# A change to a kernel

A Trainium2 kernel in Tile. Each change is traced through the code before it is run; then its result is given, and at the end why.

## The inputs

From the reference program:

~~~python
D_MODEL = 1024
BATCH = 1
SEQ = 1024
DEPTH = 2
DEC_BATCH = 8
DEC_SEQ = 1
PAST_LEN = 2048
PAGE_SIZE = 128
HEAD_DIM = 64
DILATED_GROUPS = ((128, 1), (512, 4), (2048, 16))
N_DIL = len(DILATED_GROUPS)
HEADS_PER_GROUP = 4
ATT_QKV = N_DIL * HEADS_PER_GROUP * HEAD_DIM
ATT_OUT = HEADS_PER_GROUP * HEAD_DIM
CONV_DIM = D_MODEL - ATT_OUT
CONV_WIDTH = 31
D_IN = 3 * ATT_QKV + 2 * CONV_DIM
D_FF = 4 * D_MODEL
ROT_DIM = HEAD_DIM // 4
ROPE_THETA = 500000.0
BLK = 128
ATT_SCALE = HEAD_DIM ** -0.5
RMS_EPS = 1e-6
LN_EPS = 1e-5
NEG_INF = -1e30
kernel_name = "hybrid_dilated_attn_conformer_decoder_step"
_drawn_inputs = setup_inputs
def setup_inputs(seed: int = 0) -> dict:
    key = jax.random.key(seed)
    ks = jax.random.split(key, 20)
    f32 = jnp.float32
    def nrm(k, shape, scale):
        return jax.random.normal(k, shape, f32) * scale
    def kv_shape(w):
        return (DEPTH, DEC_BATCH, 2, min(w, PAST_LEN), HEADS_PER_GROUP, HEAD_DIM)
    return {
        "x_prompt": nrm(ks[0], (BATCH, SEQ, D_MODEL), 1.0),
        "x_sample": nrm(ks[1], (DEC_BATCH, DEC_SEQ, D_MODEL), 1.0),
        "cache_kv_w128": nrm(ks[2], kv_shape(DILATED_GROUPS[0][0]), 1.0),
        "cache_kv_w512": nrm(ks[3], kv_shape(DILATED_GROUPS[1][0]), 1.0),
        "cache_kv_w2048": nrm(ks[4], kv_shape(DILATED_GROUPS[2][0]), 1.0),
        "state_conv": nrm(ks[5], (DEPTH, DEC_BATCH, CONV_WIDTH - 1, CONV_DIM), 0.5),
        "w_in": nrm(ks[6], (DEPTH, D_MODEL, D_IN), D_MODEL ** -0.5),
        "w_o": nrm(ks[7], (DEPTH, D_MODEL, D_MODEL), D_MODEL ** -0.5),
        "conv_w": nrm(ks[8], (DEPTH, CONV_WIDTH, CONV_DIM), CONV_WIDTH ** -0.5),
        "conv_b": nrm(ks[9], (DEPTH, CONV_DIM), 0.02),
        "conv_ln_g": 1.0 + nrm(ks[10], (DEPTH, CONV_DIM), 0.02),
        "conv_ln_b": nrm(ks[11], (DEPTH, CONV_DIM), 0.02),
        "norm_mix": 1.0 + nrm(ks[12], (DEPTH, D_MODEL), 0.02),
        "norm_ffn": 1.0 + nrm(ks[13], (DEPTH, D_MODEL), 0.02),
        "w_up": nrm(ks[14], (DEPTH, D_MODEL, D_FF), D_MODEL ** -0.5),
        "w_down": nrm(ks[15], (DEPTH, D_FF, D_MODEL), D_FF ** -0.5),
        "norm_final": 1.0 + nrm(ks[16], (D_MODEL,), 0.02),
    }
def setup_inputs(seed=0):
    import zlib
    import numpy as np
    out = dict(_drawn_inputs(seed))
    spreads = {}
    factors = {'conv_ln_g': 3.756, 'conv_ln_b': 4.519, 'norm_final': 8.102, 'norm_ffn': 4.282}
    for name, (base, spread) in spreads.items():
        noise = np.random.default_rng([zlib.crc32(name.encode()), seed]).standard_normal(out[name].shape)
        drawn = base * np.exp(spread * noise) if base else spread * noise
        out[name] = jnp.asarray(drawn.astype(out[name].dtype))
    for name, factor in factors.items():
        out[name] = (out[name] * factor).astype(out[name].dtype)
    return out
~~~

## The kernel

This version passes the check below. Parts that the changes do not touch are left out, as marked.

~~~python
from contextlib import ExitStack, contextmanager, nullcontext
import concourse.bass as bass
import concourse.tile as tile
from concourse import mybir
from concourse._compat import with_exitstack
F32 = mybir.dt.float32
F32R = mybir.dt.float32r
AF = mybir.ActivationFunctionType
ALU = mybir.AluOpType
AX = mybir.AxisListType
PSUM = bass.MemoryType.PSUM
DRAM = bass.MemoryType.DRAM
P = 128
D = 1024
KD = D // P
SEQ = 1024
NB = 8
TOK = SEQ + NB
DEPTH = 2
HD = 64
GROUPS = ((128, 1), (512, 4), (2048, 16))
CD = 768
NCT = CD // P
# ... lines 24 to 26 left out
ASCALE = HD ** -0.5
BANKS = {'mm': 2, 'sc': 2, 'tr': 2, 'pv': 1, 'ln': 1}
# ... lines 29 to 32 left out
PIECE_SOON = 2000
NORM_LATER = 0
QCHUNKS = ((0, 512), (512, 256), (768, 264))
CHUNKS = ((0, 384), (384, 384), (768, 264))
NORM_ROUNDS = tuple((c,) for c in CHUNKS)
LN_ROUNDS = (CHUNKS,)
TH = TOK // 2
TQ = TH // 2
HALVES = ((0, TH), (TH, TH))
QUARTERS = tuple((TQ * i, TQ) for i in range(4))
PRODUCTS = (("a12", "b21"), ("a11", "b11"), ("s2", "t2"), ("s1", "t1"), ("s3", "t3"), ("s4", "b22"), ("a22", "t4"))
LAST = (("a11", "b11"), ("s2", "t2"), ("s1", "t1"), ("s3", "t3"), ("s4", "b22"), ("a22", "t4"), ("a12", "b21"))
GROUP_SOON = 420
# ... lines 46 to 51 stand in the diff
    if u[0] == "g":
        return (2304 + P * u[1], 3072 + P * u[1])
    if u[0] == "v":
        return (1536 + 256 * u[1], 1664 + 256 * u[1])
    return (256 * u[1] + P * u[2], 768 + 256 * u[1] + P * u[2])
NPIECE = len(UNITS) * 4 + 16 + (DFF // FCH) * 16
@with_exitstack
def tile_hybrid_decoder_step(
    ctx: ExitStack,
    tc: tile.TileContext,
    xT: bass.AP,
    caches,
    stateT: bass.AP,
# ... lines 65 to 78 left out
):
    nc = tc.nc
    const = ctx.enter_context(tc.tile_pool(name="const", bufs=1))
    wp = ctx.enter_context(tc.tile_pool(name="wp", bufs=1))
    xs = ctx.enter_context(tc.tile_pool(name="xs", bufs=1))
    tp = ctx.enter_context(tc.tile_pool(name="tp", bufs=1))
    dp = ctx.enter_context(tc.tile_pool(name="dp", bufs=1, space=DRAM))
    state = {"piece": 0, "next": 0, "bank": 0, "norm": 1, "lent": []}
    def open_banks(name):
        state["scope"] = ExitStack()
        state["ps"] = state["scope"].enter_context(tc.tile_pool(name=name, bufs=1, space=PSUM, reuse_waits="tile"))
        for tag in ("sc", "mm", "tr", "pv", "ln"):
            bank(tag, f"first_{tag}{name}")
    def ps_mm(name):
        if state["lent"]:
            return bank(state["lent"].pop(0), name)
        return bank("mm", name)
    def bank(tag, name):
        return state["ps"].tile([P, 512], F32, tag=tag, name=name, bufs=BANKS[tag])
    open_banks("ps0")
    banks = ("mm", "sc", "tr", "mm", "sc", "tr", "pv")
    def ps_any(name):
        state["bank"] += 1
        return bank(banks[state["bank"] % 7], name)
    def ps_x(name):
        return bank("ln", name)
    def ps_n(name):
        state["norm"] += 1
        return bank(("ln", "tr")[state["norm"] % 2], name)
    def ps_s(name):
        return state["ps"].tile([P, 2, 256], F32, tag="sc", name=name, bufs=2)
    def ps_t(name):
        return state["ps"].tile([P, 4, P], F32, tag="tr", name=name, bufs=2)
    def ps_o(name):
        return state["ps"].tile([P, 4, P], F32, tag="pv", name=name, bufs=1)
    NC_L = 34
    prm = const.tile([P, DEPTH * NC_L + 8], F32, name="prm")
# ... lines 116 to 126 left out
    spread = const.tile([P, 4, P], F32, name="spread")
    nc.gpsimd.memset(spread, 0.0)
    for q in range(4):
        nc.gpsimd.memset(spread[32 * q:32 * q + 32, q, :], 1.0 / 32)
    copies = []
    @contextmanager
    def later(off):
        tc.cur_priority += off
        yield
        tc.cur_priority -= off
# ... lines 137 to 142 left out
        raw = pool.tile([P, 2, 256], F32, tag=tag, name=f"raw{i}", bufs=bufs)
# ... lines 144 to 150 left out
        hi = wp.tile([P, 2, 256], F32R, tag="whi", name=f"whi{name}", bufs=5)
# ... lines 152 to 161 left out
    def ws_job(out, pieces, f, xh, xl, lo, n):
        nk = 2 * len(pieces)
        for k in range(nk):
            wh, wl = pieces[k // 2]
# ... lines 166 to 170 left out
    for l in range(DEPTH):
        for b in range(NB):
            for kv in range(2):
                for g, (win, _) in enumerate(GROUPS):
# ... lines 175 to 177 left out
                    parts = max(1, win // 512)
# ... lines 179 to 185 left out
    class InOrder:
        def __init__(self):
            self.last = None
        def __call__(self, emit):
            with tc.issue_after(self.last.ins) if self.last else nullcontext():
                self.last = emit()
# ... lines 192 to 194 left out
    def big(name, dt=F32):
        return tp.tile([P, TOK], dt, tag="big", name=name, bufs=3)
    def act(k, name):
        return tp.tile([P, TOK], F32, tag="act", name=name, bufs=NCT) if k < NCT else big(name)
    def spare(name):
        return tp.tile([P, TOK], F32, tag="out", name=name, bufs=2)
    def norm_split(xk, gcol, nm, by_chunks=False):
        xh, xl, acc = [], [], None
# ... lines 203 to 212 left out
                acc = tp.tile([P, TOK], F32, tag="acc", name=f"acc{nm}", bufs=1)
# ... lines 214 to 226 left out
    def rstd_from(acc, n, eps, nm, tmp, rounds, bank_of=ps_x, more=()):
        r = tmp(f"rq{nm}")
        parts = (acc, *more)
# ... lines 230 to 252 left out
    def quarter_sums(p, sq, first=True, last=True):
        m = TH // 4
        for q in range(4):
            state["sum"] = nc.tensor.matmul(p[32 * q:32 * q + 32, 0:m], ones[:, 0:32], sq[:, m * q:m * q + m], start=first, stop=last,
                                            tile_position=(0, 32 * q), skip_group_check=True)
    def rstd_sums(acc, a, nm, p, more=()):
        parts = (acc[:, a:a + TH], *more)
# ... lines 260 to 275 left out
                state["sum"] = nc.tensor.matmul(b[:, m * q:m * q + m], spread[:, 2 * c + q, :], y, start=True, stop=True)
# ... lines 277 to 283 left out
    def layer(l, x_dram, xin, last):
        nm = f"L{l}"
        xh, xl, rstd, norm_rest = xin
        with ExitStack() as pa:
            ap_ = pa.enter_context(tc.tile_pool(name=f"A{l}", bufs=1, reuse_waits="tile"))
# ... lines 289 to 315 left out
            srow = ap_.tile([P, 3, 32], F32, tag="srow", name=f"srow{nm}")
# ... lines 317 to 438 left out
            def spread_q(p, zq):
                for b0 in range(0, NB, 4):
                    kc = ap_.tile([P, 4, P], F32, tag="kvc", name=f"kq{nm}_{p}{b0}", bufs=2)
# ... lines 442 to 445 left out
                    qb = ps_x(f"qb{nm}_{p}{b0}")
# ... lines 447 to 451 left out
            def qk_unit(g, p, pieces):
# ... lines 453 to 468 left out
                nc.vector.tensor_reduce(snew[:, 2 * p:2 * p + 2, g], prod.rearrange("p (h d) -> p h d", d=HD),
                                        axis=AX.X, op=ALU.add)
                kT = ap_.tile([P, 8, P], F32, tag="kT", name=f"kT{nm}_{g}{p}", bufs=2)
                qT = []
                for half in range(2):
# ... lines 474 to 493 left out
                    nc.scalar.activation(q, tq, AF.Copy, scale=-ASCALE)
# ... lines 495 to 497 left out
            def attend(g, p, qT, kT):
                if g not in stat:
                    stat[g] = ap_.tile([P, 8, 8], F32, tag="stat", name=f"stat{nm}_{g}", bufs=2)
                o_t = spare(f"O{nm}_{g}{p}")
                O = o_t[:, 0:SEQ]
                for half in range(2):
                    po = ps_o(f"po{nm}_{g}{p}{half}")
                    for n0 in range(4 * half, 4 * half + 4, 2):
                        tiles = []
                        sh = [ps_s(f"s{nm}_{g}{p}{n0}{h}") for h in range(2)]
                        for i in range(2):
# ... lines 509 to 511 left out
                            for h in range(2):
                                hs = slice(HD * h, HD * h + HD)
# ... lines 514 to 516 left out
                        for i, (n, blocks, w) in enumerate(tiles):
# ... lines 518 to 520 left out
                            for h in range(2):
                                c = 2 * p + h
                                nc.vector.tensor_tensor_reduce(
                                    out=sm[:, h, :w], in0=sh[h][:, i, :w], in1=mk, scale=1.0, scalar=3.0e38,
                                    op0=ALU.add, op1=ALU.min, accum_out=stat[g][:, n, c:c + 1])
                                nc.scalar.activation(sm[:, h, :w], sm[:, h, :w], AF.Exp, bias=stat[g][:, n, c:c + 1], scale=-1.0,
                                                     accum_out=stat[g][:, n, 4 + c:5 + c])
                        for sm, (n, blocks, w) in zip(sms, tiles):
# ... lines 529 to 535 left out
                            for h in range(2):
                                for b in range(nbk):
                                    v = vt[g][blocks[b]]
                                    nc.tensor.matmul(po[HD * h:HD * h + HD, n - 4 * half, :],
                                                     v[:, P * p + HD * h:P * p + HD * h + HD],
# ... lines 541 to 557 left out
                    sd = dp.tile([SEQ, 8], F32, tag=f"sd{g}", name=f"sd{nm}_{g}", bufs=1)
                    for n in range(8):
                        if g == 1:
                            nc.gpsimd.dma_start(sd.rearrange("(b i q) s -> q b i s", b=2, q=4)[n // 2, n % 2],
                                                stat[g][:, n, :])
                        else:
                            nc.gpsimd.dma_start(sd.rearrange("(c r) s -> r c s", r=16)[2 * n:2 * n + 2], stat[g][:, n, :])
                    nc.gpsimd.dma_start(mst[:, g - 1], sd.rearrange("(n p) s -> p n s", p=P))
            def sample_scores(g):
                dil = GROUPS[g][1]
                for b in range(0, NB, 2):
                    kc = ap_.tile([P, 2, 256], F32, tag="kvc", name=f"kc{nm}_{g}{b}", bufs=2)
                    qb = ap_.tile([P, 2, 256], F32, tag="kvc", name=f"qb{nm}_{g}{b}", bufs=2)
# ... lines 571 to 579 stand in the diff
                for g in range(3):
                    nc.tensor.transpose(pt[:32, g, :], srow[:, g, :], ident)
                sT = ap_.tile([32, 3, P], F32, tag="sm", name=f"sTs{nm}", bufs=2)
                nc.vector.tensor_copy(sT, pt[:32, 0:3, :])
                pn = ps_t(f"pm{nm}")
                nc.tensor.matmul(pn[:32, 0, 0:12], sel_t, snew.rearrange("p h g -> p (h g)"), start=True, stop=True)
                dg = ap_.tile([32, 3, 4], F32, tag="dg", name=f"dm{nm}")
                nc.vector.tensor_tensor(dg, pn[:32, 0, 0:12].rearrange("p (h g) -> p g h", g=3),
                                        sel[:, NB:].unsqueeze(1).to_broadcast([32, 3, 4]), op=ALU.mult)
                sn = ap_.tile([32, 3], F32, tag="sn", name=f"sn{nm}")
                nc.vector.tensor_reduce(sn, dg, axis=AX.X, op=ALU.add)
                sm = ap_.tile([32, 8], F32, tag="ssm", name=f"ssm{nm}")
                nc.vector.tensor_reduce(sm[:, 0:1], sT.rearrange("p g k -> p (g k)"), axis=AX.X, op=ALU.max)
                nc.vector.tensor_reduce(sm[:, 1:2], sn, axis=AX.X, op=ALU.max)
                nc.vector.tensor_scalar(sm[:, 2:3], sm[:, 0:1], sm[:, 1:2], -ASCALE, op0=ALU.max, op1=ALU.mult)
                nc.scalar.activation(sT, sT, AF.Exp, bias=sm[:, 2:3], scale=ASCALE, accum_out=sm[:, 3:4])
                nc.scalar.activation(sn, sn, AF.Exp, bias=sm[:, 2:3], scale=ASCALE, accum_out=sm[:, 4:5])
                nc.vector.tensor_tensor(sm[:, 5:6], sm[:, 3:4], sm[:, 4:5], op=ALU.add)
                nc.vector.reciprocal(sm[:, 6:7], sm[:, 5:6])
                nc.vector.tensor_scalar(sT, sT, sm[:, 6:7], None, op0=ALU.mult)
                nc.vector.tensor_scalar(sn, sn, sm[:, 6:7], None, op0=ALU.mult)
# ... lines 601 to 606 left out
                nc.vector.tensor_tensor(dg, sn.unsqueeze(1).to_broadcast([32, 4, 3]),
                                        sel[:, NB:].unsqueeze(2).to_broadcast([32, 4, 3]), op=ALU.mult)
# ... lines 609 to 613 left out
            def sample_values(pk_s, pn_s):
                vacc = []
                for g in range(3):
                    for i in range(2):
# ... lines 618 to 626 left out
                        nc.vector.tensor_tensor(v3, v3, pk_s[:, g, 16 * i:16 * i + 16].unsqueeze(2).to_broadcast([P, 16, HD]),
                                                op=ALU.mult)
# ... lines 629 to 631 left out
                for g in range(3):
                    vn = ap_.tile([NB, 4, HD], F32, tag="kvc", name=f"vnew{nm}_{g}", bufs=2)
                    nc.gpsimd.dma_start(vn.rearrange("p h d -> p (h d)"), vdram[g])
                    nc.vector.tensor_tensor(vn, vn, pn_s[:, :, g:g + 1].to_broadcast([NB, 4, HD]), op=ALU.mult)
# ... lines 636 to 648 left out
            def merge(p):
# ... lines 650 to 659 left out
                nc.scalar.activation(ww, ww, AF.Exp, scale=-1.0)
# ... lines 661 to 685 left out
                acc = tp.tile([P, TOK], F32, tag="acc", name=f"lnacc{nm}", bufs=1)
# ... lines 687 to 734 left out
            ch, cl = [None] * KD, [None] * KD
            def cat_split(k, src, halves):
                h = xs.tile([P, TOK], F32R, tag="xh", name=f"ch{nm}_{k}", bufs=8)
                lo = xs.tile([P, TOK], F32R, tag="xl", name=f"cl{nm}_{k}", bufs=8)
# ... lines 739 to 754 left out
            for j in range(NCT):
# ... lines 756 to 763 left out
            def w_job(part, un, f, pieces, k0, nk, lo, w, bank_of):
                p = bank_of(f"wo{nm}_{part}{un}{f}{lo}")
                ws_job(p, pieces, P * f, ch[k0:k0 + nk], cl[k0:k0 + nk], lo, w)
                xo = x[2 * un + f][:, lo:lo + w]
                nc.vector.tensor_tensor(xo, xo, p[:, :w], op=ALU.add)
        def w_job(un, f, pieces, lo, w):
            p = ps_mm(f"wo{nm}_{un}{f}{lo}")
            ws_job(p, pieces, P * f, ch[2:], cl[2:], lo, w)
            xo = x[2 * un + f][:, lo:lo + w]
            nc.vector.tensor_tensor(xo, xo, p[:, :w], op=ALU.add)
        for un in range(3):
            pieces = [next_piece() for _ in range(3)]
            for f in range(2):
                for lo, w in CHUNKS:
                    w_job(un, f, pieces, lo, w)
        state["scope"].close()
        with ExitStack() as pb:
            bp = pb.enter_context(tc.tile_pool(name=f"B{l}", bufs=1, reuse_waits="tile"))
            pf = pb.enter_context(tc.tile_pool(name=f"pf{l}", bufs=1, space=PSUM, reuse_waits="tile"))
            base = l * NPIECE + len(UNITS) * 4 + 16
            def pair(tag, name):
                return pf.tile([P, 2, 512], F32, tag=tag, name=name, bufs=2)
            def parts_of(op, name):
                out = []
                for i in range(2):
                    if op in ("t3", "b11", "t2", "t1", "b12"):
                        hl = [xs.tile([P, TOK], F32R, tag=t, name=f"{op}{t}{name}{i}", bufs=8) for t in ("xh", "xl")]
                    else:
                        hl = [bp.tile([P, TOK], F32R, tag=t, name=f"{op}{t}{name}{i}", bufs=6) for t in ("oh", "ol")]
                    out.append(tuple(t.rearrange("p (k t) -> p k t", k=2) for t in hl))
                return out
            def held(ids):
                h, lo = (bp.tile([P, TOK], F32R, tag=t, name=f"{t}w{ids[0]}", bufs=6) for t in ("oh", "ol"))
                out = []
                for j, i in enumerate(ids):
                    raw = load_piece(i, wp, "raw", RAW)
                    hv, lv = (t[:, 512 * j:512 * j + 512].rearrange("p (a b) -> p a b", a=2) for t in (h, lo))
                    nc.scalar.activation(hv, raw, AF.Copy)
                    nc.vector.tensor_tensor(lv, raw, hv.bitcast(F32), op=ALU.subtract)
                    out.append((hv, lv))
                return out
            def block(out, f, pieces, parts, first, last):
                for q in range(2):
                    for k, (h, lo_t) in enumerate(parts):
                        wh, wl = (t[:, k % 2, P * f:P * f + P] for t in pieces[k // 2])
                        h, lo_t = (t[:, TQ * q:TQ * q + TQ] for t in (h, lo_t))
                        o = out[:, q, 0:TQ]
                        nc.tensor.matmul(o, wh, h, start=first and k == 0, stop=False, skip_group_check=True)
                        nc.tensor.matmul(o, wh, lo_t, start=False, stop=False, skip_group_check=True)
                        nc.tensor.matmul(o, wl, h, start=False, stop=last and k == len(parts) - 1, skip_group_check=True)
            i0 = state["next"]
            with later(-min(PIECE_SOON, tc.cur_priority)):
                last_un = [piece_at(i) for i in (i0, i0 + 1, i0 + 2)]
                last_att, first_att = piece_at(i0 + 6), piece_at(i0 + 3)
            with later(-min(GROUP_SOON, tc.cur_priority)):
                w_att = [first_att, *held((i0 + 4, i0 + 5)), last_att]
                w0 = {"a11": held((base, base + 1)), "a21": held((base + 4, base + 5))}
            acc = tp.tile([P, TOK], F32, tag="acc", name=f"accf{nm}", bufs=1)
            class Norm:
                def __init__(self, a):
                    self.a, self.sq, self.n = a, [], 0
                def take(self, k):
                    xk = x[k][:, self.a:self.a + TH]
                    nc.gpsimd.dma_start(x_scr[:, k, self.a:self.a + TH], xk)
                    self.n += 1
                    cs = slice(self.a, self.a + TH)
                    if self.n == 1:
                        nc.scalar.activation(acc[:, cs], xk, AF.Square)
                        return
                    sq = spare(f"sqf{nm}{k}{self.a}")[:, 0:TH]
                    nc.scalar.activation(sq, xk, AF.Square)
                    if self.n > KD - 2:
                        self.sq.append(sq)
# ... lines 837 to 846 stand in the diff
                    nc.scalar.activation(acc[:, self.a:self.a + TH].rearrange("p (q n) -> p q n", q=2), b[:, :, 0:TQ], AF.Copy)
                def scale(self, ks):
                    for k in ks:
                        xk = x[k][:, self.a:self.a + TH]
                        mm = nc.vector.scalar_tensor_tensor(xk, xk, prow(l, "ffn", k), acc[:, self.a:self.a + TH], op0=ALU.mult, op1=ALU.mult)
                    return mm
            norms = [Norm(a) for a, _ in HALVES]
            def cat(ks, a):
                return [(ch[k][:, a:a + TH], cl[k][:, a:a + TH]) for k in ks]
            def add_to(k, a, p):
                xo = x[k][:, a:a + TH].rearrange("p (q n) -> p q n", q=2)
                with later(-min(LAST_SOON, tc.cur_priority)):
                    return nc.vector.tensor_tensor(xo, xo, p[:, :, 0:TQ], op=ALU.add)
            def projection(t, beside=(), scaling=()):
                a, norm = HALVES[t][0], norms[t]
                order, scaling = InOrder(), list(scaling)
                def take(k, p):
                    if scaling:
                        order(lambda: add_to(k, a, p))
                        for emit in (scaling.pop(0), scaling.pop(0)):
                            order(emit)
                    else:
                        add_to(k, a, p)
                    norm.take(k)
                out = [pair("pa", f"wl{nm}{t}{f}") for f in range(2)]
                for f in range(2):
                    block(out[f], f, last_un, cat(range(2, KD), a), True, False)
                    if beside:
                        beside[f]()
                for f in range(2):
                    block(out[f], f, w_att[3:], cat(range(2), a), False, True)
# ... lines 878 to 884 stand in the diff
            def splits(op, src):
                o = ops[op] = parts_of(op, f"U{nm}")
                def split(i):
                    h, lo_t = (t[:, i % 2, :] for t in o[i // 2])
                    nc.scalar.activation(h, src(i), AF.Copy)
                    return nc.vector.tensor_tensor(lo_t, src(i), h.bitcast(F32), op=ALU.subtract)
                return [lambda i=i: split(i) for i in range(4)]
            def split_tokens(op, src):
                for split in splits(op, src):
                    split()
            b11, b12 = (lambda i: x[i][:, 0:TH]), (lambda i: x[i][:, TH:])
            b21, b22 = (lambda i: x[4 + i][:, 0:TH]), (lambda i: x[4 + i][:, TH:])
            projection(0)
            nc.scalar.activation(first_table, x[0][:, 0:1], AF.Abs_reciprocal_sqrt)
            scales = [lambda k=k: norms[0].scale((k,)) for k in range(KD)]
            projection(1, (norms[0].sums, norms[0].spread),
                       (*scales[4:], *splits("b21", b21), *scales[:4], *splits("b11", b11)))
            with later(-min(GROUP_SOON, tc.cur_priority)):
                w0 |= {"a12": [piece_at(base + 2), piece_at(base + 3)], "a22": [piece_at(base + 6), piece_at(base + 7)]}
            c0 = {}
# ... lines 905 to 912 stand in the diff
                            out[n, f] = pair("pa" if n[1:2] == "1" else "pb", f"{n}u{nm}{f}")
                        parts = [(h[:, k, :], lo_t[:, k, :]) for h, lo_t in ops[op] for k in range(2)]
                        block(out[n, f], f, w0[blk], parts, first, not first)
                        if (n, blk, f) in beside:
# ... lines 917 to 923 stand in the diff
                            nc.scalar.activation(o, out[n, f][:, :, 0:TQ], AF.Relu)
                            if f:
                                nc.scalar.activation(c0[n], c0[n], AF.Square)
            def second_half():
                norms[1].spread()
                norms[1].scale(range(4, 8))
# ... lines 930 to 936 stand in the diff
            for i in range(4):
                nc.vector.tensor_tensor(b11(i), b12(i), b11(i), op=ALU.subtract)
            for i in range(2):
                t2 = big(f"t2{nm}_{i}").rearrange("p (k t) -> p k t", k=2)
                for j in range(2):
                    nc.vector.tensor_tensor(t2[:, j, :], b22(2 * i + j), b11(2 * i + j), op=ALU.subtract)
                nc.scalar.activation(o[i][0], t2, AF.Copy)
                nc.vector.tensor_tensor(o[i][1], t2, o[i][0].bitcast(F32), op=ALU.subtract)
                for j in range(2):
                    nc.vector.tensor_tensor(b21(2 * i + j), b21(2 * i + j), t2[:, j, :], op=ALU.subtract)
            split_tokens("t1", b11)
            for i in range(4):
                nc.vector.tensor_tensor(b12(i), b22(i), b12(i), op=ALU.subtract)
            split_tokens("t3", b12)
            split_tokens("t4", b21)
            def group(name, idx, drain, order=PRODUCTS, beside={}, early=False):
                raw, w = {}, {}
                def load(blk):
                    raw[blk] = [load_piece(idx(blk, i), *((wp, "raw", RAW) if blk == "a12" else (bp, "rawb", 7))) for i in range(2)]
                def sums(step):
                    if step == "s2":
                        for n in ("s1", "s2"):
                            t = tp.tile([P, TOK], F32, tag="act", name=f"{n}{name}", bufs=NCT) if early else spare(f"{n}{name}")
                            raw[n] = [t[:, 512 * i:512 * i + 512].rearrange("p (a b) -> p a b", a=2) for i in range(2)]
                        todo = [("s1", "a21", "a22", ALU.add), ("s2", "s1", "a11", ALU.subtract), ("s3", "a11", "a21", ALU.subtract)]
                        raw["s3"], raw["s4"] = raw["a21"], raw["s2" if order is LAST else "a12"]
                    elif step == "s4" and order is LAST:
# ... lines 964 to 966 left out
                    if (step == "s4") == (order is LAST):
                        todo.append(("s4", "a12", "s2", ALU.subtract))
# ... lines 969 to 971 left out
                banks = {}
                with later(-min(GROUP_SOON, tc.cur_priority)):
                    for blk in ("a12", "a11", "a21", "a22"):
                        load(blk)
                for blk, op in order:
                    with later(-min(SUMS_SOON if early and blk == "s2" else GROUP_SOON, tc.cur_priority)):
                        sums(blk)
                    with later(-min(GROUP_SOON, tc.cur_priority)):
                        w = [split_piece(raw[blk][i], f"{blk}{name}{i}") for i in range(2)]
                        if (blk,) in beside:
                            beside[blk,]()
                    tag, first, last = {"a12": ("d", True, True), "a11": ("a", True, False), "s2": ("a", False, False),
                                        "s1": ("b", True, False), "s3": ("a", False, False), "s4": ("b", False, True),
                                        "a22": ("a", False, True)}[blk]
                    by_quarters = order is LAST and blk == LAST[-1][0]
                    for q, f in ((0, 0), (0, 1), (1, 0), (1, 1)) if by_quarters else ((0, 0), (1, 0), (0, 1), (1, 1)):
# ... lines 988 to 994 stand in the diff
                                wh, wl = (t[:, k % 2, P * f:P * f + P] for t in w[k // 2])
                                h, lo_t = (t[:, k % 2, TQ * q:TQ * q + TQ] for t in ops[op][k // 2])
                                o = out[:, q, 0:TQ]
                                nc.tensor.matmul(o, wh, h, start=first and k == 0, stop=False, skip_group_check=True)
                                nc.tensor.matmul(o, wh, lo_t, start=False, stop=False, skip_group_check=True)
                                mm = nc.tensor.matmul(o, wl, h, start=False, stop=last and k == 3, skip_group_check=True)
                        if "last" in beside:
                            beside["mm"] = mm
                        if by_quarters:
                            with later(-LAST_SOON):
                                beside["ending"](lambda: drain(blk, f, q, out[:, q, 0:TQ]))
                            if (blk, q, f) in beside:
                                beside[blk, q, f]()
                        elif q == 1:
                            with later(-LAST_SOON if order is LAST else 0):
                                drain(blk, f, None, out[:, :, 0:TQ])
                            if (blk, f) in beside:
                                beside[blk, f]()
            NG = DFF // FCH
            fd = [dp.tile([7, P, TOK], F32, tag=f"fd{g}", name=f"fd{nm}_{g}", bufs=1) for g in range(NG)]
            at = {op: i for i, (_, op) in enumerate(PRODUCTS)}
            two = lambda t: t.rearrange("p (f q n) -> p f q n", f=2, q=2)
            def fold(g, c):
                t = {n: big(f"{n}f{nm}_{g}") for n in ("t3", "t2", "t4")}
                t["t1"], t["b11"], t["b21"], t["b22"] = c["f12"], c["f11"], c["f21"], c["f22"]
                for o, a, b in (("t3", "b22", "t1"), ("t1", "t1", "b11"), ("t2", "b22", "t1"), ("t4", "b21", "t2")):
# ... lines 1021 to 1023 left out
            fold(0, c0)
            for g in range(1, NG):
                c = {}
                def drain(step, f, _, p, g=g, c=c):
                    def room(n):
                        if f == 0:
                            c[n] = tp.tile([P, TOK], F32, tag="act", name=f"{n}{nm}_{g}", bufs=NCT)
                        return two(c[n])[:, f]
                    def square(n):
                        if f == 1:
                            nc.vector.scalar_tensor_tensor(c[n], c[n], 0.0, c[n], op0=ALU.max, op1=ALU.mult)
# ... lines 1035 to 1038 left out
                    if step == "a12":
                        nc.scalar.activation(room("f11"), p, AF.Copy)
                    elif step == "a11":
                        add("f11")
# ... lines 1043 to 1050 left out
                    else:
                        nc.scalar.activation(room("f21"), p, AF.Relu)
                        if f == 1:
                            nc.scalar.activation(c["f21"], c["f21"], AF.Square)
                group(f"U{nm}_{g}", lambda blk, i, g=g: base + 16 * g + {"a11": 0, "a12": 2, "a21": 4, "a22": 6}[blk] + i, drain, early=g == 1)
                fold(g, c)
            y = []
            for k in range(KD):
# ... lines 1059 to 1061 left out
            for c in range(NG // 2):
                ops.clear()
                for _, op in PRODUCTS:
                    o = ops[op] = parts_of(op, f"D{nm}_{c}")
                    for i in range(2):
                        h, lo_t = o[i]
                        nc.gpsimd.dma_start(lo_t.rearrange("p k t -> p (k t)").bitcast(F32), fd[2 * c + i][at[op]])
                        if op not in ("b22", "t4"):
                            nc.scalar.activation(h, lo_t.bitcast(F32), AF.Copy)
                            nc.vector.tensor_tensor(lo_t, lo_t.bitcast(F32), h.bitcast(F32), op=ALU.subtract)
                def last_operands():
                    for op in ("b22", "t4"):
                        for h, lo_t in ops[op]:
# ... lines 1075 to 1077 left out
                for u in range(2):
# ... lines 1079 to 1088 left out
                    group(f"D{nm}_{c}{u}", lambda blk, i, c=c, u=u: base + 16 * (2 * c + i) + 8 + 4 * u
                          + {"a11": 0, "a12": 1, "a21": 2, "a22": 3}[blk], drain,
                          *((LAST, last.steps(y, pair)) if c == NG // 2 - 1 and u == 1 else
                            (PRODUCTS, {("s1",): last_operands} if u == 0 else {})))
            state["next"] = base + 16 * NG
        if l < DEPTH - 1:
            open_banks(f"ps{l + 1}")
    early = []
    def first(k):
# ... lines 1098 to 1107 left out
    class Last:
        def __init__(self, l):
            self.l = l
        def steps(self, y, pair):
            self.y, self.pair = y, pair
            self.ordered = InOrder()
            self.acc = tp.tile([P, TOK], F32, tag="acc", name=f"accl{self.l}", bufs=1)
            self.begun, self.more = set(), {TH: [], 0: [], TQ: []}
            self.xh, self.xl = {}, {}
            self.beside = b = {"last": [], "mm": None}
            b |= {("s2", 1): self.first, ("s3", 1): lambda: self.second(6), ("s4", 1): lambda: self.second(4), ("a22", 0): self.third, ("a22", 1): self.fourth,
                    ("a12", 0, 0): lambda: self.scaled(1), ("a12", 0, 1): lambda: (self.quarter(0), self.scaled(2)),
                    ("a12", 1, 0): lambda: (self.sums(0), self.scaled(3)),
                    ("a12", 1, 1): lambda: (self.quarter(1), self.scaled(1), self.close(0), self.sums(1), self.close(1)),
                    "ending": self.ending}
            return b
        def ending(self, emit):
            if self.l == DEPTH - 1:
                self.ordered(emit)
            else:
                emit()
        def take(self, k, a, n):
            x, cs = self.y[k][:, a:a + n], slice(a, a + n)
            if self.l < DEPTH - 1:
                g = prow(self.l + 1, "mix", k)
                if k not in self.xh:
                    for t, to in (("xh", self.xh), ("xl", self.xl)):
                        to[k] = xs.tile([P, TOK], F32R, tag=t, name=f"{t}m{self.l + 1}_{k}", bufs=8)
                nc.scalar.activation(self.xh[k][:, cs], x, AF.Copy, scale=g)
                nc.vector.scalar_tensor_tensor(self.xl[k][:, cs], x, g, self.xh[k][:, cs].bitcast(F32), op0=ALU.mult, op1=ALU.subtract)
                nc.sync.dma_start(x_scr[:, k, cs], x)
            if a // TQ in self.begun:
                name = f"sql{self.l}{k}{a}"
                sq = (spare(name) if self.l < DEPTH - 1 else xs.tile([P, TOK], F32, tag="xl", name=name, bufs=8))[:, 0:n]
                nc.scalar.activation(sq, x, AF.Square)
                if a == TH and (self.l == DEPTH - 1 or k < 6) or a == 0 and n == TH and k == 7 and self.l == DEPTH - 1:
                    self.more[a].append(sq)
                elif self.l == DEPTH - 1 and n == TQ:
# ... lines 1146 to 1148 left out
            else:
                nc.scalar.activation(self.acc[:, cs], x, AF.Square)
                self.begun |= set(range(a // TQ, (a + n) // TQ))
        def out(self, k, a, n):
            cs = slice(a, a + n)
            xc = self.y[k][:, cs]
            self.ordered(lambda: nc.vector.scalar_tensor_tensor(xc, xc, prm[:, DEPTH * NC_L + k:DEPTH * NC_L + k + 1],
                                                                self.acc[:, cs], op0=ALU.mult, op1=ALU.mult))
            (nc.scalar if a == TQ and k % 2 else nc.sync).dma_start(yT[:, k, cs], xc)
        def scaled(self, n):
            if self.l == DEPTH - 1:
                for _ in range(n):
                    self.out(self.next, TH, TH)
                    self.next += 1
        def first(self):
            for k in range(4):
                self.take(k, 0, TOK)
        def second(self, k):
            with later(-LAST_SOON):
                self.take(k, TH, TH)
                self.take(k + 1, TH, TH)
        def third(self):
# ... lines 1171 to 1182 stand in the diff
        def quarter(self, q):
            for k in (4, 5):
# ... lines 1185 to 1193 stand in the diff
                    mm = nc.tensor.matmul(p, ones, sq, start=i == 0, stop=i == len(parts) - 1)
            self.beside["last"].append(mm)
            vt = spare(f"rqy{q}")
            self.v, self.t = vt[:, 0:TQ], vt[:, TQ:2 * TQ]
            y = self.acc[:, cs]
            nc.scalar.activation(y, p, AF.Abs_reciprocal_sqrt, scale=1.0 / D, bias=eps_of[1e-6])
            nc.scalar.activation(self.v, p, AF.Identity, scale=-0.5 / D, bias=half_eps)
            nc.scalar.activation(self.t, y, AF.Square)
        def close(self, q):
            if self.l < DEPTH - 1:
                return
            y, t, v = self.acc[:, TQ * q:TQ * q + TQ], self.t, self.v
            self.ordered(lambda: nc.vector.tensor_tensor(t, t, v, op=ALU.mult))
            self.ordered(lambda: nc.vector.scalar_tensor_tensor(y, t, 1.5, y, op0=ALU.add, op1=ALU.mult))
            for k in range(KD):
                self.out(k, TQ * q, TQ)
        def rest(self):
            def sums():
                self.power = rstd_sums(self.acc, 0, f"l{self.l}", ps_x(f"rsl{self.l}"))
            return sums, lambda: rstd_spread(self.power, self.acc, 0, ps_n)
    x_scr = dp.tile([P, KD, TOK], F32, tag="xscr", name="x_scr", bufs=1)
    h, lo, acc, sq = norm_split(first, lambda k: prow(0, "mix", k), "m0", True)
# ... lines 1216 to 1219 left out
    cwt = const.tile([P, DEPTH, NCT, CW], F32, name="cwt")
    with tc.issue_after(state["load"].ins):
# ... lines 1222 to 1226 left out
    hsum = const.tile([P, DEPTH, NCT, 16], F32, name="hsum")
    nc.vector.tensor_copy(hsum[:, :, :, 15], cwt[:, :, :, 0])
    nc.vector.tensor_tensor(hsum[:, :, :, 0:15], cwt[:, :, :, 30:0:-2], cwt[:, :, :, 29::-2], op=ALU.add)
    cb2 = const.tile([P, DEPTH, NCT], F32, name="cb2")
    for l in range(DEPTH):
        nc.vector.tensor_scalar(cb2[:, l], prm[:, NC_L * l + 16:NC_L * l + 16 + NCT], 2.0, None, op0=ALU.mult)
    rstd_from(acc, D, 1e-6, "m0", spare, NORM_ROUNDS, ps_n, (sq,))
    xin = (h, lo, acc, None)
    for l in range(DEPTH):
        src = (lambda k: xT[:, k, :]) if l == 0 else (lambda k: x_scr[:, k, :])
        last = Last(l)
        layer(l, src, xin, last)
        if l < DEPTH - 1:
            xin = (last.xh, last.xl, last.acc, last.rest())
_KV = ("cache_kv_w128", "cache_kv_w512", "cache_kv_w2048")
def _constants(np):
# ... lines 1243 to 1253 left out
    def trig(t):
        ang = t.astype(np.float32)[..., None] * inv
        cos, sin = np.cos(ang.astype(np.float64)), np.sin(ang.astype(np.float64))
        return np.stack([np.concatenate([cos, cos], axis=-1), np.concatenate([-sin, sin], axis=-1)], axis=-2).astype(np.float32)
    rope = np.stack([trig(t) for t in (t0, t1, t2)], axis=1)
    rope_s = np.broadcast_to(trig(np.array([2048])), (NB, 2, 16))
    r = np.arange(32)[:, None]
    sel = np.concatenate([r // 4 == np.arange(NB)[None, :], r % 4 == np.arange(4)[None, :]], axis=1).astype(np.float32)
    return masks, rope, np.ascontiguousarray(rope_s), np.eye(P, dtype=np.float32), sel, np.ascontiguousarray(sel[:, 0:NB].T)
def _layout(np, v):
    xT = np.concatenate([v["x_prompt"][0].T, v["x_sample"][:, 0].T], axis=1)
    xT = xT.reshape(KD, P, TOK).transpose(1, 0, 2)
# ... lines 1266 to 1268 left out
    for l in range(DEPTH):
        w_in, w_o, up, down = v["w_in"][l], v["w_o"][l], v["w_up"][l], v["w_down"][l]
        for u in UNITS:
            a, b = unit_cols(u)
            unit(np.concatenate([w_in[:, a:a + P], w_in[:, b:b + P]], axis=1))
# ... lines 1274 to 1296 left out
def _build(arrays):
# ... lines 1298 to 1300 left out
    ins = [nc.dram_tensor(f"in_{i}_dram", a.shape, mybir.dt.from_np(a.dtype), kind="ExternalInput").ap()
# ... lines 1302 to 1323 left out
~~~

## The check

Each version is built for the chip and then run in the instruction-level simulator with its race detector on. The run must end, and the outputs must be finite and agree with the reference within bounds. A version can fail by a data race, a semaphore race, a deadlock, NaN or inf, wrong values, a read of memory that it has not written, or a refusal by the build. The simulator fills memory that was never written with NaN and refuses most reads of bytes that still belong to an earlier tile. Tile gives a tile its slot at its first write; tiles of one tag take their slots in the order in which the code first writes them, while other ready work may be reordered; a deadlock over slots is found when the kernel is built.

## Change 1, to the kernel above

~~~diff
--- before.py
+++ after.py
@@ -46,6 +46,7 @@
 SUMS_SOON = 200
 LAST_SOON = 900
 GATE_SOON = 300
+SCORES_LATER = 600
 STEPS = (('g', 0), ('v', 2), ('g', 1), ('g', 2), ('qk', 2, 0), ('at', 2, 0), ('qk', 2, 1), ('at', 2, 1), ('g', 3), ('v', 1), ('g', 4), ('qk', 1, 0), ('at', 1, 0), ('g', 5), ('qk', 0, 0), ('qk', 1, 1), ('ln',), ('at', 1, 1), ('v', 0), ('at', 0, 0), ('qk', 0, 1), ('mg', 0), ('sv',), ('at', 0, 1), ('mg', 1))
 UNITS = tuple(s for s in STEPS if s[0] in ("g", "v", "qk"))
 def unit_cols(u):
@@ -571,9 +572,10 @@
                     nc.sync.dma_start(kc, caches[g][l, b:b + 2, 0].rearrange("b (i s) h d -> i s b (h d)", s=dil)[:, 0])
                     nc.gpsimd.dma_start(qb.rearrange("p b d -> p (b d)"),
                                         qdram[g][b:b + 2, :].rearrange("b d -> (b d)").unsqueeze(0).to_broadcast([P, 512]))
-                    nc.vector.tensor_tensor(kc, kc, qb, op=ALU.mult)
-                    nc.vector.tensor_reduce(srow[:, g, 4 * b:4 * b + 8], kc.rearrange("p b (h d) -> p (b h) d", d=HD),
-                                            axis=AX.X, op=ALU.add)
+                    with later(SCORES_LATER):
+                        nc.vector.tensor_tensor(kc, kc, qb, op=ALU.mult)
+                        nc.vector.tensor_reduce(srow[:, g, 4 * b:4 * b + 8], kc.rearrange("p b (h d) -> p (b h) d", d=HD),
+                                                axis=AX.X, op=ALU.add)
             mst = ap_.tile([P, 2, 8, 8], F32, tag="mst", name=f"mst{nm}")
             def sample_softmax():
                 pt = ps_t(f"sT{nm}")
@@ -837,10 +839,10 @@
                     else:
                         nc.vector.tensor_tensor(acc[:, cs], acc[:, cs], sq, op=ALU.add)
                 def sums(self):
-                    p = pair("pb", f"rsf{nm}{self.a}")[:, 0, :]
+                    p = pair("pa" if self.a else "pb", f"rsf{nm}{self.a}")[:, 0, :]
                     self.y = rstd_sums(acc, self.a, f"f{nm}", p, self.sq)
                 def spread(self):
-                    b, m = pair("pb", f"rbf{nm}{self.a}"), TH // 4
+                    b, m = pair("pa" if self.a else "pb", f"rbf{nm}{self.a}"), TH // 4
                     for q in range(4):
                         nc.tensor.matmul(b[:, q // 2, m * (q % 2):m * (q % 2) + m], spread[:, q, :], self.y, start=True, stop=True,
                                          skip_group_check=True)
@@ -878,7 +880,7 @@
                     take(6 + f, out[f])
                 for un in range(3):
                     for f in range(2):
-                        p = pair(("pb", "pa", "pa")[(2 * un + f) % 3], f"wa{nm}{t}{un}{f}")
+                        p = pair(("pb", "pa", "pb")[un], f"wa{nm}{t}{un}{f}")
                         block(p, f, w_att[un:un + 1], cat(range(2), a), True, True)
                         take(2 * un + f, p)
             ops = {}
@@ -905,8 +907,9 @@
             def first_chunk(t, beside={}):
                 names = ("f11", "f21") if t == 0 else ("f12", "f22")
                 out = {}
-                for n, blk, op in zip(names * 2, ("a12", "a22", "a11", "a21"), ("b21", "b21", "b11", "b11") if t == 0 else
-                                      ("b22", "b22", "b12", "b12")):
+                for n, blk, op in zip(names * 2 if t else (names[0], names[0], names[1], names[1]),
+                                      ("a12", "a22", "a11", "a21") if t else ("a12", "a11", "a22", "a21"),
+                                      ("b22", "b22", "b12", "b12") if t else ("b21", "b11", "b21", "b11")):
                     first = (n, 0) not in out
                     for f in range(2):
                         if first:
@@ -917,7 +920,7 @@
                             beside[n, blk, f]()
                         if not first:
                             if f == 0:
-                                c0[n] = (tp.tile([P, TOK], F32, tag="acc", name=f"f11{nm}_0", bufs=1) if n == "f11" else
+                                c0[n] = (big(f"f11{nm}_0") if n == "f11" else
                                          spare(f"f21{nm}_0") if n == "f21" else
                                          tp.tile([P, TOK], F32, tag="act", name=f"{n}{nm}_0", bufs=NCT))
                             o = c0[n].rearrange("p (f q n) -> p f q n", f=2, q=2)[:, f]
@@ -930,7 +933,7 @@
                 split_tokens("b22", b22)
                 norms[1].scale(range(4))
                 split_tokens("b12", b12)
-            first_chunk(0, {("f11", "a12", 0): norms[1].sums, ("f21", "a22", 0): second_half})
+            first_chunk(0, {("f11", "a11", 1): norms[1].sums, ("f21", "a22", 0): second_half})
             first_chunk(1)
             o = ops["t2"] = parts_of("t2", f"U{nm}")
             ops["t1"] = None
@@ -988,7 +991,7 @@
                         if first and q == 0:
                             banks[tag, f] = pair("pa" if tag == "a" else "pb", f"p{tag}{name}{f}")
                         elif by_quarters and q == 1:
-                            banks[tag, f] = pair("pa", f"p{tag}{name}{f}b")
+                            banks[tag, f] = pair(("pa", "pb")[f], f"p{tag}{name}{f}b")
                         out = banks[tag, f]
                         with tc.issue_after(beside["last"][-1].ins) if beside.get("last") else nullcontext():
                             for k in range(4):
@@ -1171,12 +1174,15 @@
             with later(-LAST_SOON), tc.issue_after(self.beside["mm"].ins):
                 self.power = rstd_sums(self.acc, TH, f"l{self.l}", self.pair("pb", f"rsl{self.l}")[:, 0, :], self.more[TH])
             self.beside["last"].append(state["sum"])
-        def fourth(self):
+        def spread_second(self):
             with later(-LAST_SOON), tc.issue_after(self.beside["mm"].ins):
                 b = self.pair("pa", f"rbh{self.l}")
                 rstd_spread(self.power, self.acc, TH, lambda n: b[:, int(n[-1]), :])
             self.beside["last"].append(state["sum"])
+        def fourth(self):
             self.next = 0
+            if self.l == DEPTH - 1:
+                self.spread_second()
             for k in (6, 7):
                 self.take(k, 0, TH)
             self.scaled(1)
@@ -1185,9 +1191,11 @@
                 self.take(k, TQ * q, TQ)
         def sums(self, q):
             if self.l < DEPTH - 1:
+                if q == 0:
+                    self.spread_second()
                 return
             cs = slice(TQ * q, TQ * q + TQ)
-            p = self.p = self.pair("pb", f"rsq{q}")[:, 0, 0:TQ]
+            p = self.pair("pb", f"rsq{q}")[:, 0, 0:TQ]
             parts = [self.acc[:, cs], *(sq[:, cs] for sq in self.more[0] if sq.shape[-1] == TH), *(sq for sq in self.more[TQ * q] if sq.shape[-1] == TQ)]
             with tc.issue_after(self.beside["mm"].ins):
                 for i, sq in enumerate(parts):
~~~

### Trace

1. The diff in order.
 - `SCORES_LATER = 600`, and `sample_scores` wraps the multiply and reduce in `later(...)`: scheduling priority only, tag `kvc` and `srow`.
 - `Norm.sums`/`spread`: the second half (`self.a = TH`) takes PSUM tag `pa` instead of `pb`.
 - `projection`: the attention pairs go to `pb`, `pa`, `pb` by `un`.
 - `first_chunk`: half 0 runs f11 fully (a12, a11), then f21 (a22, a21).
 - `c0["f11"]` moves from tag `acc` (bufs 1) to tag `big` (bufs 3) in pool `tp`.
 - The beside key for `norms[1].sums` becomes `("f11", "a11", 1)`.
 - `group`: the second-quarter pair is `pa` for f = 0 and `pb` for f = 1.
 - `Last`: the spread becomes `spread_second`, called in `fourth` for the last layer and in `sums(0)` otherwise; `self.p` becomes `p`.

2. `sample_scores`. Do the delayed reads leave `kvc` stuck? `kc` and `qb` are first written by DMAs outside the `later`; two slots hold one pair, and the next pair waits for the multiply and reduce of the current one. Those two need only that pair and `srow`. Lower priority delays them but adds no edge. The data edges to the transposes of `srow` remain. This closes on the fact that the two instructions have no new predecessor.

3. PSUM in the second phase. `pair` is [P, 2, 512] fp32 = 4096 bytes, two banks; two tags of two buffers are 4 × 2 = 8 banks, the whole PSUM. In `projection`, `out` takes both `pa` slots; `take(6 + f, out[f])` reads them. Then un 0 takes pb, pb; un 1 pa, pa; un 2 pb, pb. Each pair is one block and one `add_to`, so each slot frees by its own add. For projection(1) the beside calls use `self.a = 0`, hence `pb`, before the un pairs. No cycle.

4. `first_chunk(0)` by hand. zip gives (f11, a12, b21), (f11, a11, b11), (f21, a22, b21), (f21, a21, b11). Sums are a12·b21 + a11·b11 and a22·b21 + a21·b11, the same products as before. `first = (n, 0) not in out` is true on trips 1 and 3 and false on 2 and 4, so start and stop flags fit. `pa` holds f11 f0 and f11 f1. On trip 2, f = 0 drains by Relu; on f = 1 `norms[1].sums` takes `pa`, the slot of f11 f0, already read by a Relu earlier in the code. `second_half` at `("f21", "a22", 0)` takes `pa` again, the slot of f11 f1, drained at the end of trip 2. PSUM closes, provided the Relu into `c0["f11"]` can get its SBUF slot.

5. That slot. `big` has `bufs=3`, `act` has `bufs=NCT` = 6, `out` 2, `acc` 1. The allocation of `x` is on lines left out, so its place is derived. The eight `x[k]` are [P, 1032] fp32 and live through the B phase. `ch`/`cl` fill the 8 + 8 `xh`/`xl` buffers while projection runs, `spare` rotates for `sq`, and `acc` holds `accf`. The printed helper `act(k, name)` puts indices 0 to 5 in `act` and 6, 7 in `big`, which is exactly eight tiles. So x[6] and x[7] take two `big` slots and one remains.

6. Who used the third? Before the change, `t2 = big(f"t2{nm}_{i}")` for i = 0, then 1. t2_0 took the third slot, was split into `o[0]` and subtracted from b21(0), b21(1), then released; t2_1 followed in the same slot. After the change the tag order is x6, x7, f11, t2_0, t2_1, then the fold's tiles. f11 is first written on trip 2 of `first_chunk(0)`, so it takes the third slot before t2_0.

7. Can any of the three free before the first write of t2_0?
 - x[6]: `b21`/`b22` of index 2 are x[6]. The i = 1 trip reads `b22(2 * i + j)` into t2_1 and rewrites `b21(2 * i + j)` with it. That is after t2_1, which comes after t2_0 in the tag.
 - x[7]: the same at index 3.
 - f11: read as `b11` in `fold(0, c0)`, where `t["b11"] = c["f11"]`. The list runs ("t3", "b22", "t1") and then ("t1", "t1", "b11"). The second overwrites `t1`, which the first reads, so it must follow it; the first writes `t3`, a `big(...)` tile behind t2_0 and t2_1 in the order.

8. Could reordering rescue it? `c0["f12"]` in `act` shows the case that does work: its Relu can wait while splits of x run on, because those splits do not need f12. Here the blocked write is t2_0 itself, and every release it could use lies behind a later first write of `big`. x[6] and x[7] wait for t2_1, t2_1 waits its turn after t2_0, and f11 waits for the fold's t3, also after t2_0. No independent work breaks that cycle. If x were spread over `act` and `big` in another order, every x tile has a use at or after the t2 loop (b11 in the t1 split, b12 in t3, b21 in t4), and `b11(0)`, `b22(0)` are inputs of t2_0, so two x tiles in `big` give the same count.

9. `group` and `Last`. On a12 under LAST: pd0 and pd1 take `pb`, then f = 0's second quarter `pa`, f = 1's `pb`. The last layer's `rsq0` takes `pb` after pd0 is drained, pd1b reuses pd1, `rsq1` reuses a drained slot. For l = 0 `spread_second` at `sums(0)` reads `self.power` from `third`, called earlier at ("a22", 0), and takes `pa`. `self.p` has no other printed reader; the matmuls use the local `p`. Nothing fails here on the printed lines.

10. Weighing: arithmetic and PSUM rotation hold. The moved tile f11 takes the only free `big` slot and keeps it past the t2 loop, where t2_0 needs it. The cycle is over slots and holds on every schedule, so the build should find it before any simulation. The uncertainty is the unprinted line that places `x`. Forecast: deadlock over the `big` slots, in layer 0.

Verdict before the run: it deadlocks (chance of passing: 8 in 100).

### Result

The version deadlocked.

~~~text
DeadlockException: Deadlock detected!
Tile raw109_7498 (needed by I-7499, InstDMACopy from kernel.py::145) is waiting for a slot of tag 'rawb' of pool 'B0' (bufs=7); all of that tag's slots are held by raw108_7496, raw92_7032, raw93_7034, raw96_7037, raw97_7039, raw98_7042, raw99_7044.
Tile raw111_7493 (needed by I-7494, InstDMACopy from kernel.py::145) is waiting for a slot of tag 'raw' of pool 'wp' (bufs=3); all of that tag's slots are held by raw110_7491, raw94_7027, raw95_7030.
Tile whia12UL0_11_7051 (needed by I-7053, InstActivation from kernel.py::154) is waiting for a slot of tag 'whi' of pool 'wp' (bufs=5); all of that tag's slots are held by whi78_6455, whi79_6461, whi82_6468, whi83_6474, whia12UL0_10_7047.
Tile rhfL0516_6591 (needed by I-6592, InstTensorScalarPtr from kernel.py::268) is waiting for a slot of tag 'big' of pool 'tp' (bufs=3); all of that tag's slots are held by f11L0_0_6552, xL0_6_5445, xL0_7_5447.
If the tiles on a line above must be live at the same time, raise bufs= for their tag or give some of them another tag.
  line 1320, in kernel: nc = _build(arrays)
  line 1312, in _build: with tile.TileContext(nc, schedule_with_timeline_sim=True) as tc:
~~~

## Trying a fix

Step 7 found that f11L0_0_6552, xL0_6_5445 and xL0_7_5447 hold all big slots; the message's waiter is rhfL0516_6591, the second half's norm tile, rather than t2_0. Repair: use spare for f11, with norms[1].sums before its first write, using pb because f11's pairs hold pa; sums then releases both held sq tiles.

~~~diff
--- before.py
+++ after.py
@@ -840,5 +840,5 @@
                         nc.vector.tensor_tensor(acc[:, cs], acc[:, cs], sq, op=ALU.add)
                 def sums(self):
-                    p = pair("pa" if self.a else "pb", f"rsf{nm}{self.a}")[:, 0, :]
+                    p = pair("pb", f"rsf{nm}{self.a}")[:, 0, :]
                     self.y = rstd_sums(acc, self.a, f"f{nm}", p, self.sq)
                 def spread(self):
@@ -921,5 +921,5 @@
                         if not first:
                             if f == 0:
-                                c0[n] = (big(f"f11{nm}_0") if n == "f11" else
+                                c0[n] = (spare(f"f11{nm}_0") if n == "f11" else
                                          spare(f"f21{nm}_0") if n == "f21" else
                                          tp.tile([P, TOK], F32, tag="act", name=f"{n}{nm}_0", bufs=NCT))
@@ -934,5 +934,5 @@
                 norms[1].scale(range(4))
                 split_tokens("b12", b12)
-            first_chunk(0, {("f11", "a11", 1): norms[1].sums, ("f21", "a22", 0): second_half})
+            first_chunk(0, {("f11", "a11", 0): norms[1].sums, ("f21", "a22", 0): second_half})
             first_chunk(1)
             o = ops["t2"] = parts_of("t2", f"U{nm}")
~~~

The third big slot is again free for rhf, then t2_0 and t2_1. At a11, f = 0, the sums matmuls read the two sq tiles before f11 is allocated; f11 and f21 then fill the two out slots until fold(0), while group 1 uses act for its sums. The spread still uses pa after f11 drains. The main risk is an out allocation on a left-out line of fold, or a later fault hidden so far. Chance of passing: 79 in 100.

The patched version passed the check.

The run confirms that all slot waits of the build now close, and the simulator accepts the result; the patched version was not run on a chip. The patch cures the fault. It gives up `pa` for the second half's sums, while its spread keeps `pa`, and f11's first Relu now waits for an `out` slot that the sums' matmuls release. The run tested the three hunks together, so none is proven alone. The patch leaves the tags `rawb`, `raw` and `whi` as they were, so the other three waits in the message were no deadlock of their own. The try credits step 7 with the three holders of `big`; steps 5 and 6 had placed them. That `rstd_sums` reads the two held `sq` tiles by matmuls rests on left-out lines.

## Why change 1 failed

The cycle that the build met closes inside `first_chunk(0)`, before the t2 loop. f11's first write is the f = 0 Relu of the (f11, a11) trip, and `norms[1].sums` stood at `("f11", "a11", 1)`, behind it. The second halves of x[6] and x[7] are scaled by `norms[1].scale`, which needs `norms[1].spread`, which reads `self.y` from those sums. So both x tiles wait for the very tile that waits for them, and f11 is read last in `fold(0, c0)`, which stands later in the code. That the tile is allocated within `rstd_sums` is likely; the line is left out.

The rule is Tile's: a tile gets its slot at its first write, and tiles of one tag are first written in code order. Before the change f11 stood in `acc`, and the sums ran at `("f11", "a12", 0)`, before its first write.

On a chip. The build stops while the instructions are being ordered, so no program exists and nothing reaches a chip.

The trace in hindsight. Steps 5 and 6 decided it, and they hold in this: f11 takes the last `big` slot beside x[6] and x[7]. Step 5 derived the two x tiles without seeing their allocation. Its claim that the x tiles "live through the B phase" is false: in `fold(0, c0)`, t4 is computed from t2, so both are in `big` at once, and with three slots x[6] or x[7] must have been released by then.

The blocked tile was misnamed. Step 6: "the tag order is x6, x7, f11, t2_0"; the second half's norm tile stands between f11 and t2_0. Step 8: "Here the blocked write is t2_0 itself"; the blocked write belongs to `norms[1].sums`. Step 10: "where t2_0 needs it"; the slot is needed earlier, inside `first_chunk(0)`. Step 4 followed that call's PSUM tag only; its SBUF tile is on left-out lines. No run reached the t2_0 cycle behind it, and the patched version removes both by taking f11 out of `big`.

To carry over. When a tile moves into a tag with few slots, list every tile of that tag first written during its lifetime, including temporaries inside helpers called between its first write and last read, and check whether the other holders' release depends on one of them.
